# A change to a kernel

A Trainium2 kernel in raw Bass. Each change is traced through the code before it is run; then its result is given, and at the end why.

## The inputs

From the reference program:

~~~python
D_MODEL = 1024
BATCH = 1
SEQ = 2048
DEPTH = 2
CHUNK = 64
D_MIX = D_MODEL
HEAD_DIM = 64
ATT_WIDTH = D_MIX // 2
ATT_HEADS = ATT_WIDTH // HEAD_DIM
ATT_KV_HEADS = ATT_HEADS // 4
ATT_GROUP = ATT_HEADS // ATT_KV_HEADS
KV_WIDTH = ATT_KV_HEADS * HEAD_DIM
WINDOW = 128
WINDOW_CHUNKS = WINDOW // CHUNK
POOL_WIDTH = D_MIX // 4
POOL_WINDOWS = (2, 4, 8, 16)
POOL_GROUPS = len(POOL_WINDOWS)
POOL_GROUP_DIM = POOL_WIDTH // POOL_GROUPS
RET_WIDTH = D_MIX // 4
RET_HEADS = RET_WIDTH // HEAD_DIM
ROPE_BASE = 10000.0
IN_SIZES = (ATT_WIDTH, KV_WIDTH, KV_WIDTH, POOL_WIDTH, RET_WIDTH, RET_WIDTH, RET_WIDTH, RET_WIDTH)
D_IN = sum(IN_SIZES)
IN_SPLITS = [int(s) for s in np.cumsum(IN_SIZES)[:-1]]
N_EXPERTS = 32
N_EXPERT_GROUPS = 8
EXPERTS_PER_GROUP = N_EXPERTS // N_EXPERT_GROUPS
TOP_K = 2
D_EXPERT = D_MODEL // 2
EPS = 1e-6
kernel_name = "hybrid_swa_pool_retention_grouped_moe"
_drawn_inputs = setup_inputs
def setup_inputs(seed: int = 0) -> dict:
    key = jax.random.key(seed)
    ks = jax.random.split(key, 16)
    f32 = jnp.float32
    n = lambda k, shape, sc: jax.random.normal(k, shape, f32) * sc
    return {
        "x": n(ks[0], (BATCH, SEQ, D_MODEL), 1.0),
        "norm_mix": 1.0 + n(ks[1], (DEPTH, D_MODEL), 0.1),
        "w_in": n(ks[2], (DEPTH, D_MODEL, D_IN), D_MODEL ** -0.5),
        "q_norm": 1.0 + n(ks[3], (DEPTH, HEAD_DIM), 0.1),
        "k_norm": 1.0 + n(ks[4], (DEPTH, HEAD_DIM), 0.1),
        "sinks": n(ks[5], (DEPTH, ATT_HEADS), 0.5),
        "pool_w": n(ks[6], (DEPTH, POOL_GROUPS, POOL_GROUP_DIM, POOL_GROUP_DIM), POOL_GROUP_DIM ** -0.5),
        "pool_scale": 1.0 + n(ks[7], (DEPTH, POOL_WIDTH), 0.1),
        "w_out": n(ks[8], (DEPTH, D_MIX, D_MODEL), 0.5 * D_MIX ** -0.5),
        "norm_ffn": 1.0 + n(ks[9], (DEPTH, D_MODEL), 0.1),
        "router_w": n(ks[10], (D_MODEL, N_EXPERTS), D_MODEL ** -0.5),
        "router_b": n(ks[11], (N_EXPERTS,), 0.01),
        "w_gate": n(ks[12], (DEPTH, N_EXPERTS, D_MODEL, D_EXPERT), D_MODEL ** -0.5),
        "w_up": n(ks[13], (DEPTH, N_EXPERTS, D_MODEL, D_EXPERT), D_MODEL ** -0.5),
        "w_down": n(ks[14], (DEPTH, N_EXPERTS, D_EXPERT, D_MODEL), 0.5 * D_EXPERT ** -0.5),
    }
def setup_inputs(seed=0):
    import zlib
    import numpy as np
    out = dict(_drawn_inputs(seed))
    spreads = {}
    factors = {'sinks': 6.636}
    for name, (base, spread) in spreads.items():
        noise = np.random.default_rng([zlib.crc32(name.encode()), seed]).standard_normal(out[name].shape)
        drawn = base * np.exp(spread * noise) if base else spread * noise
        out[name] = __import__('jax').numpy.asarray(drawn.astype(out[name].dtype))
    for name, factor in factors.items():
        out[name] = (out[name] * factor).astype(out[name].dtype)
    return out
~~~

## The kernel

This version passes the check below. Parts that the changes do not touch are left out, as marked.

~~~python
from contextlib import ExitStack
import numpy as np
import concourse.bass as bass
from concourse import mybir
P = 128
SEQ, D, DEPTH = 2048, 1024, 2
TILES = SEQ // P
DC = D // P
DIN = 2048
HD = 64
QW, KVW, UW, RW = 512, 128, 256, 256
Q0, K0, V0 = 0, QW, QW + KVW
# ... lines 13 to 15 left out
NE, DE = 32, 512
FC = DE // P
NT = 168
WIDTHS = (P,) + (NT,) * 3 + (155,) * 3 + (150,) * 3 + (145,) + (140,) * 3 + (135,) * 3 + (130,) + (P,) * 14
# ... lines 20 to 26 left out
GMAX = max(GROUPS)
PIECE = D // 4
# ... lines 29 to 34 stand in the diff
ARENA = 26440
WINDOWS = (2, 4, 8, 16)
F32 = mybir.dt.float32
I32 = mybir.dt.int32
U32 = mybir.dt.uint32
ALU = mybir.AluOpType
ACT = mybir.ActivationFunctionType
X = mybir.AxisListType.X
CONSTS = {}
# ... lines 44 to 51 left out
def constant_arrays():
    c = np.zeros((P, NCONST), np.float64)
    def put(name, a):
        at, n = CONSTS[name]
# ... lines 56 to 71 left out
    put("slot0", np.tile(STRIDE * np.arange(NE), (P, 1)))
# ... lines 73 to 84 left out
    at = (np.arange(SEQ) % P + 1)[:, None]
    scale = np.concatenate([gamma[None] ** at, gamma[None] ** -at * HD ** -0.5], 1)
# ... lines 87 to 113 left out
def program(nc, x, small, w_in, w_out, w_gate, w_up, w_down, consts_d, rot_d, pads_d, out):
    hrows = nc.dram_tensor("hrows", (SEQ + PADS, D), F32).ap()
    table = nc.dram_tensor("table", (NE * STRIDE, 2), I32).ap()
    hpieces, opieces = (t.rearrange("t (a c) -> (t a) c", a=4) for t in (hrows, out))
    ohalves = out.rearrange("t (k c) -> (t k) c", k=2)
    with ExitStack() as ctx:
        def sb(name, cols, dt=F32):
            return ctx.enter_context(nc.sbuf_tensor(name, [P, cols], dt))
        def sem(name):
            return ctx.enter_context(nc.semaphore(name))
        bank = [ctx.enter_context(nc.psum_tensor(f"bank{i}", [P, 512], F32)) for i in range(8)]
        bA, bB, bC, bD, bE, bF, bIP0, bIP1 = bank
        bIP = [bIP0, bIP1]
        cst = sb("cst", NCONST)
        def const(name, p0=0, p1=P):
            at, n = CONSTS[name]
            return cst[p0:p1, at:at + n]
        ident, before, ones, causal = (const(n) for n in ("ident", "before", "ones", "causal"))
# ... lines 132 to 142 left out
        gffn8 = par[:, 572:580]
# ... lines 144 to 146 left out
        tab = sb("tab", NE * GMAX * 2, I32)[:, :].rearrange("p (i g c) -> p i g c", i=NE, g=GMAX)
        quarter = sb("quarter", GMAX, I32)
        tab0 = sb("tab0", 2, I32)
        row0 = sb("row0", 1, I32)
        order = sb("order", 32, I32)
        chosen = sb("chosen", 1, I32)
        keyed = sb("keyed", 32)
        stat = sb("stat", 64)
# ... lines 155 to 160 left out
        def part(phase, n):
            at = used[phase]
            used[phase] = at + n
            assert used[phase] <= ARENA, used
            return arena[:, at:at + n]
        xf, xq = part("mix", D), part("mix", D)
        xr = [part("mix", D) for _ in range(2)]
        hq, hT = part("mix", D), part("mix", D).rearrange("p (d n) -> p d n", d=DC)
        proj = [part("mix", DIN) for _ in range(2)]
        h2n, h2T = part("mix", D), part("mix", D).rearrange("p (d n) -> p d n", d=DC)
        sq, qn, kn = part("mix", 640), part("mix", 512), part("mix", 256)
        rivals = sq[:, 0:256].rearrange("p (g j k) -> p g j k", g=8, j=4)
        keys, hot_keys, ranks, count = sq[:, 0:32], sq[:, 32:96], sq[:, 96:98], sq[:, 98:102]
        rk = part("mix", 512)
        rtmp = part("mix", 1024).rearrange("p (n h d) -> p n h d", n=4, h=8)
        rt = [part("mix", 512).rearrange("p (n h d) -> p n h d", n=2, h=8) for _ in range(2)]
# ... lines 177 to 193 left out
        mixT = part("mix", D).rearrange("p (d n) -> p d n", d=DC)
        es, sc, bi, losses = (part("mix", 32) for _ in range(4))
        r32, oh1, oh2, pick, slots, junk = (part("mix", 32) for _ in range(6))
# ... lines 197 to 202 stand in the diff
        xT_all = [part("moe", DC * 32 * GMAX) for _ in range(2)]
        sgm_all, hTm_all = (part("moe", FC * NT) for _ in range(2))
        rows0 = xg[0][:, 0:D]
        piece = part("moe", NE * GMAX).bitcast(I32).rearrange("p (i g) -> p i g", i=NE)
        consts_full, pad_rows = sem("consts_full"), sem("pad_rows")
        par_full, wout_full = sem("par_full"), sem("wout_full")
        win_scaled = sem("win_scaled")
        win_full = [sem(f"win_full{n}") for n in range(4)]
        win0_full = [sem(f"win0_full{q}") for q in range(4)]
        xr_full, rt_full = ([sem(f"{n}_full{b}") for b in range(2)] for n in ("xr", "rt"))
        xf_full, xq_full = sem("xf_full"), sem("xq_full")
        x_stored, h_stored, table_clear = sem("x_stored"), sem("h_stored"), sem("table_clear")
        w_full = [[sem(f"w_full{g}{b}") for b in range(2)] for g in range(3)]
# ... lines 216 to 221 stand in the diff
        proj_psum, proj_ready = sem("proj_psum"), sem("proj_ready")
        qk_ready, rope_ready, pe_qkrT = sem("qk_ready"), sem("rope_ready"), sem("pe_qkrT")
        qkT_ready, rT_ready, pe_scores = sem("qkT_ready"), sem("rT_ready"), sem("pe_scores")
        neg_max, exp_done, probs_ready = sem("neg_max"), sem("exp_done"), sem("probs_ready")
        inner_ready, pe_h2T, h2T_ready, pe_router = sem("inner_ready"), sem("pe_h2T"), sem("h2T_ready"), sem("pe_router")
        pe_ykv, kvd_read, ysq_ready, z_ready = sem("pe_ykv"), sem("kvd_read"), sem("ysq_ready"), sem("z_ready")
        exp_gate, silu_ready, yc_ready = sem("exp_gate"), sem("silu_ready"), sem("yc_ready")
        pe_pT, pT_ready, maps_ready, pe_fold, fold_ready = sem("pe_pT"), sem("pT_ready"), sem("maps_ready"), sem("pe_fold"), sem("fold_ready")
# ... lines 230 to 233 left out
        hq_full, pe_parts, h2T_half, r2_ready, sumsq_2, h2n_ready = sem("hq_full"), sem("pe_parts"), sem("h2T_half"), sem("r2_ready"), sem("sumsq_2"), sem("h2n_ready")
# ... lines 235 to 241 left out
        x_turned, xT_ready = sem("x_turned"), sem("xT_ready")
        y_turned, y_scaled = sem("y_turned"), sem("y_scaled")
# ... lines 244 to 252 left out
        def xT_at(b, w):
            return xT_all[b].rearrange("p (n w) -> p n w", n=DC)[:, :, 0:w]
# ... lines 255 to 263 left out
        def wait_alone(e, s, value):
            e.wait_ge(s, value)
            e.sem_inc(passed, 1)
# ... lines 267 to 271 left out
        def experts(run):
            for i in range(NE):
                run(i, i // 2, i % 2, WIDTHS[i])
# ... lines 275 to 278 left out
        def read_rounds(e, l):
            wait_alone(e, rounds_ready, l + 1)
            return e.value_load(rounds[0:1, 0:1], min_val=1, max_val=ROUNDS)
        def rows(t):
            return bass.ds(t * P, P)
        @block.sync
        def _(e):
# ... lines 286 to 288 left out
            with e.Fori(0, DEPTH) as l:
# ... lines 290 to 320 left out
                with e.If(l > 0):
                    load_par()
                    wait_alone(e, x_adds, h0 * 2 + 1)
                    load_pieces(0)
                    load_x(xf, xf_full, 0)
                def rest():
                    load_win(3, 0, DC, win_full[3])
                    e.dma_start(wout[:, :, :], w_out[bass.ds(l, 1)].rearrange(
# ... lines 329 to 337 stand in the diff
                    t0 = l * TILES + s
                    wait_alone(e, x_new, t0 * 2)
                    e.dma_start(out[rows(s - 1), :], xr[1 - b]).then_inc(x_stored, 16)
                    if s < TILES - 1:
                        wait_alone(e, h2T_ready if s > 1 else hT_ready, t0 - 1 if s > 1 else t0 + 1)
                        wait_alone(e, x_stored, t0 * 16)
                        for a in range(4):
                            e.dma_start(hq[32 * a:32 * a + 32, :].rearrange("p (g c) -> p g c", g=4),
                                        out[rows(s - 1), PIECE * a:PIECE * a + PIECE].rearrange("(g s) c -> s g c", g=4)).then_inc(hq_full, 16)
# ... lines 347 to 359 stand in the diff
                        e.dma_start(rt[b].rearrange("p n h d -> p (n h d)"), rot_d[rows(s), :]).then_inc(rt_full[b], 16)
                        if has_next(s):
                            wait_alone(e, sumsq_f, t0 + 1)
# ... lines 363 to 365 left out
                        if tail:
                            wait_alone(e, x_stored, (t0 - 1) * 16)
# ... lines 368 to 372 left out
                def load_weights(i, b, n=None):
                    for g in range(2):
                        for k, w in enumerate((w_gate, w_up)):
                            src = w[bass.ds(l, 1), bass.ds(i, 1), :, :].rearrange("o u (p d) f -> p (o u d) f", d=DC)
                            e.dma_start(wexp[:, b, g, k * 2048:(k + 1) * 2048].rearrange("p (d f) -> p d f", d=4),
                                        src[:, 4 * g:4 * g + 4, :]).then_inc(w_full[g][b], 16)
                    if n is not None:
                        wait_alone(e, down_done, n + 1)
                    for k in range(2):
                        src = w_down[bass.ds(l, 1), bass.ds(i, 1), k * 256:(k + 1) * 256, :]
                        e.dma_start(wexp[:, b, 2, k * 2048:(k + 1) * 2048].rearrange("p (f c) -> p f c", f=2),
                                    src.rearrange("o u (f p) c -> p (o u f) c", p=P)).then_inc(w_full[2][b], 16)
# ... lines 385 to 396 left out
                R = read_rounds(e, l)
                with e.Fori(0, R) as r:
                    h = e.snap(halves)
                    wait_alone(e, x_adds, h * 2 + 1)
                    def expert(i, half, b, w):
                        n = h * 2 + i
                        wait_alone(e, gu_done, n * 2 + 2)
                        if i == 0:
                            first = e.value_load(order[0:1, 0:1], min_val=0, max_val=NE - 1)
                            slot = e.snap(first * STRIDE + r * w)
                            with e.If(r > 0):
                                load_table0(slot)
                        if i < NE - 1:
                            following = e.value_load(order[0:1, i + 1:i + 2], min_val=0, max_val=NE - 1)
                            load_table(i + 1, e.snap(following * STRIDE + r * WIDTHS[i + 1]), tab_full[(i + 1) % 4])
                        if i == 0:
# ... lines 413 to 419 stand in the diff
                    e.reg_add(halves, halves, NE // 2)
            wait_alone(e, x_adds, e.snap(halves) * 2 + 1)
# ... lines 422 to 428 stand in the diff
            for k in range(2):
                e.memset(v0w[k], 0.0)
# ... lines 431 to 437 left out
            e.tensor_copy(tab[:, :, :, 0], const("spare").unsqueeze(1).to_broadcast([P, NE, GMAX]))
            e.drain()
            halves = e.alloc_register("pool_halves")
# ... lines 441 to 446 stand in the diff
                    o = 1 - b
                    if back:
# ... lines 449 to 452 left out
                    if front:
# ... lines 454 to 456 left out
                        dst = rk.rearrange("p (h k d) -> p h k d", h=8, k=2)
# ... lines 458 to 490 left out
                        for ph, total in ((slice(0, 64), sums), (slice(64, P), sums2)):
# ... lines 492 to 495 left out
                            e.tensor_tensor(dT[b][ph], total[ph, :, 16:],
                                            const("per_window", ph.start, ph.stop).unsqueeze(2).to_broadcast([64, 2, P]), ALU.mult)
                        e.drain()
                        e.tensor_tensor(dT[b], dT[b], uT[:, :, 16:], ALU.subtract).then_inc(pool_ready, 1)
# ... lines 500 to 505 stand in the diff
                            e.indirect_dma_start(
                                table, bass.IndirectOffsetOnAxis(ap=sloti[b][:, k:k + 1].bitcast(U32), axis=0),
                                pay[b][:, 2 * k:2 * k + 2], None).then_inc(slots_written, 16)
                        wait_alone(e, slots_written, (t0 - 1) * 32)
                        e.nop().then_inc(slots_free, 1)
                steps(e, step)
# ... lines 512 to 519 stand in the diff
                        e.tensor_tensor(piece[:, i, 0:GROUPS[i]], tab[:, i, 0:GROUPS[i], 0], quarter[:, 0:GROUPS[i]], ALU.add)
                        if i == NE - 1:
                            for k in range(2):
                                e.tensor_scalar(piece[:, i, GMAX - 2 + k:GMAX - 1 + k], tab[:, i, GMAX - 1, 0:1], 0.5, float(k), ALU.mult, ALU.add)
# ... lines 524 to 538 stand in the diff
                        if i >= 2:
                            wait_alone(e, x_turned, h * 2 + i - 1)
                        for g in range(GATHERS[i]):
                            e.indirect_dma_start(xg[b][:, g * PIECE:(g + 1) * PIECE], None, hpieces, bass.IndirectOffsetOnAxis(
                                ap=piece[:, i, g:g + 1].bitcast(U32), axis=0)).then_inc(gathered[b], 16)
                    def add(i, b, w):
                        done = turn * TURN_PARTS + sum(PARTS[:i])
                        if i == NE - 1:
                            for k in range(2):
                                wait_alone(e, y_scaled, done + k + 1)
                                e.indirect_dma_start(ohalves, bass.IndirectOffsetOnAxis(
# ... lines 550 to 555 stand in the diff
                                                 ysb[b][:, 0:D], None, compute_op=ALU.add).then_inc(added, 16)
                        else:
# ... lines 558 to 562 left out
                        wait_alone(e, added, (turn * TURN_ADDS + sum(ADDS[:i + 1])) * 16)
                        e.nop().then_inc(x_adds, 1)
                    def expert(i, half, b, w):
                        gather(i, b, w)
                        if i >= 2:
                            add(i - 2, b, WIDTHS[i - 2])
# ... lines 569 to 574 left out
        def _(e):
            halves = e.alloc_register("act_halves")
            e.reg_mov(halves, 0)
            turns = e.alloc_register("act_turns")
# ... lines 579 to 581 left out
            with e.Fori(0, DEPTH) as l:
# ... lines 583 to 603 left out
                def step(s, b, front, back, tail):
# ... lines 605 to 626 left out
                    if back:
                        e.wait_ge(neg_max, t0)
                        for k in range(2):
                            for g in range(4):
                                n = 4 * k + g
                                a(pr[:, k, g], (bC, bD)[k][:, g * P:(g + 1) * P], ACT.Exp, bias=stat[:, 16 + n:17 + n],
                                  scale=1.0, accum_out=stat[:, 24 + n:25 + n])
# ... lines 634 to 642 left out
                    def router():
# ... lines 644 to 647 left out
                        a(es, bA[:, 256:288], ACT.Exp, scale=stat[:, 1:2]).then_inc(exp_router, 1)
                    def sumsq_new(s, o):
                        e.wait_ge(x_new, (l * TILES + s) * 2)
                        a(squares, xr[o], ACT.Square, accum_out=stat[:, 4:5]).then_inc(sumsq_2, 1)
                    def h2T_in():
                        e.wait_ge(pe_h2T, l * 2 + s - TILES + 1)
                        a(h2T[:, 4:8], bB[:, :].rearrange("p (d n) -> p d n", d=4), ACT.Copy).then_inc(h2T_half, 1)
                    if tail and not back:
# ... lines 656 to 661 stand in the diff
                            a(ysq[:, k], (bE, bF)[k][:, 256:384].rearrange("p (h e) -> p h e", h=2), ACT.Square)
                        e.drain().then_inc(ysq_ready, 1)
                    if front:
# ... lines 665 to 667 left out
                        a(rfb, bA[:, 384:512], ACT.Copy).then_inc(rfb_ready, 1)
# ... lines 669 to 678 left out
                    if front:
                        e.wait_ge(proj_psum, t0 * 4 + 4)
                        a(proj[b][:, 1536:2048], bIP1[:, :], ACT.Copy, scale=rf[b]).then_inc(proj_ready, 1)
                    if back:
                        e.wait_ge(pe_pv, t0)
# ... lines 684 to 700 stand in the diff
                            if i >= 2:
                                e.wait_ge(x_adds, h * 2 + i)
                            for k in range(2):
                                if k == 0:
                                    e.wait_ge(down_half, turn * TURN_ROWS + sum(BY_ROWS[:i + 1]))
                                else:
                                    e.wait_ge(down_done, h * 2 + i + 3)
                                a(ysb[b][:, 512 * k:512 * k + 512], (bF, bIP0)[k][:, :], ACT.Copy,
                                  scale=weight.bitcast(F32)).then_inc(y_scaled, 1)
                            e.drain().then_inc(y_turned, 1)
# ... lines 711 to 715 left out
                    def expert(i, half, b, w):
                        n = h * 2 + i
                        sgm = at_width(sgm_all, w)
                        if i > 0:
                            y_scale(i - 1, 1 - b)
                        e.wait_ge(gu_done, n * 2 + 5)
                        a(sgm[:, 0:2], bC[:, 0:3 * w].rearrange("p (k n) -> p k n", n=w)[:, 0::2], ACT.Silu).then_inc(silu_done, 1)
                        a(sgm[:, 2], gu_at(2, 0, w), ACT.Silu).then_inc(silu_done, 1)
                        e.wait_ge(gu_done, n * 2 + 6)
                        a(sgm[:, 3], gu_at(3, 0, w), ACT.Silu).then_inc(silu_done, 1)
# ... lines 726 to 730 left out
        def _(e):
# ... lines 732 to 757 left out
            def bc(ap, shape):
                return ap.to_broadcast(shape)
# ... lines 760 to 764 left out
            with e.Fori(0, DEPTH) as l:
# ... lines 766 to 769 left out
                v.tensor_copy(base[:, :], const("slot0"))
# ... lines 771 to 776 left out
                e.wait_ge(x_adds, e.snap(halves) * 2 + 1)
                hT_of(0)
                norm_front(l, 0, 0)
                def norm_2(s, o):
                    t0 = l * TILES + s
# ... lines 782 to 789 stand in the diff
                def add_x(s, o, k):
                    e.wait_ge(pe_oproj, (l * TILES + s - 1) * 2 + k + 1)
# ... lines 792 to 794 left out
                    v.tensor_tensor(xr[o][:, cols], xr[o][:, cols], bIP[k][:, :], ALU.add).then_inc(x_new, 1)
                def step(s, b, front, back, tail):
# ... lines 797 to 831 left out
                        e.drain().then_inc(neg_max, 1)
                    if tail and s != TILES:
# ... lines 834 to 839 stand in the diff
                        e.wait_ge(exp_gate, t0)
                        v.tensor_scalar(eg, eg, 1.0, None, ALU.add)
# ... lines 842 to 844 left out
                        v.tensor_tensor(sg, eg, proj[o][:, RG0:RG0 + RW], ALU.mult).then_inc(silu_ready, 1)
# ... lines 846 to 967 left out
                def place(l, s, b, bank=bE):
# ... lines 969 to 972 left out
                    v.tensor_copy(pay[b][:, :].rearrange("p (k c) -> p k c", k=2)[:, :, 0], tok[:, :])
                    e.drain()
# ... lines 975 to 980 stand in the diff
                    v.tensor_tensor_reduce(junk, oh2, slots, 1.0, 0.0, ALU.mult, ALU.add, slotf[:, 1:2])
# ... lines 982 to 987 stand in the diff
                    v.scalar_tensor_tensor(out=r32, in0=junk, scalar=32.0, in1=const("place32"), op0=ALU.mult, op1=ALU.add)
# ... lines 989 to 991 left out
                    v.scalar_tensor_tensor(out=junk, in0=r32, scalar=ranks[:, 0:1], in1=const("place32"),
# ... lines 993 to 999 stand in the diff
                    v.tensor_copy(chosen[:, :], ranks[:, 1:2]).then_inc(chosen_ready, 1)
                v.tensor_scalar(tok[:, :], bc(const("token"), [P, 2]), 4.0, None, ALU.mult)
                e.drain()
                steps(e, step)
                v.tensor_tensor(base[:, :], base[:, :], const("slot0"), ALU.subtract)
# ... lines 1005 to 1013 left out
                for k, what in enumerate((ranks[:, 0:1], const("token"))):
# ... lines 1015 to 1020 stand in the diff
                e.drain()
                v.tensor_tensor(junk, junk, const("per_width"), ALU.mult)
# ... lines 1023 to 1028 left out
                e.drain()
                v.tensor_reduce(count[:, 1:2], junk[:, 0:ROUNDS], X, ALU.add)
# ... lines 1031 to 1037 stand in the diff
                        xT = xT_at(b, w)
                        e.wait_ge(gathered[b], (turn * LANE_GATHERS[b] + lane_gathers_to(i)) * 16)
# ... lines 1040 to 1047 left out
                        v.tensor_tensor(xT, xT, bc(gffn8.unsqueeze(2), [P, DC, w]), ALU.mult).then_inc(xT_ready, 1)
                    def y_turn(i, n, b, w):
# ... lines 1050 to 1053 left out
                        for k, bk in enumerate((bF, bIP0, bIP1)):
                            m = 3 if k < 2 else 2
# ... lines 1056 to 1066 stand in the diff
                        if i >= 1 and not BY_ROWS[i - 1]:
                            y_turn(i - 1, n - 1, 1 - b, WIDTHS[i - 1])
                        e.wait_ge(silu_done, n * 3 + 1)
                        v.tensor_tensor(hTm[:, 0], sgm[:, 0], gu_at(0, 1, w), ALU.mult).then_inc(hid_ready, 1)
                        e.wait_ge(silu_done, n * 3 + 2)
                        v.tensor_tensor(hTm[:, 1:3], sgm[:, 1:3], bD[:, 0:3 * w].rearrange("p (k n) -> p k n", n=w)[:, 0::2],
                                        ALU.mult).then_inc(hid_ready, 1)
                        e.wait_ge(silu_done, n * 3 + 3)
                        v.tensor_tensor(hTm[:, 3], sgm[:, 3], gu_at(3, 1, w), ALU.mult).then_inc(hid_ready, 1)
                        if i < NE - 1:
                            x_in(i + 1, n + 1, 1 - b, WIDTHS[i + 1])
# ... lines 1078 to 1081 left out
        def _(e):
            halves = e.alloc_register("pe_halves")
            e.reg_mov(halves, 0)
            turns = e.alloc_register("pe_turns")
            e.reg_mov(turns, 0)
            mm = nc.tensor.matmul
# ... lines 1088 to 1090 left out
            with e.Fori(0, DEPTH) as l:
                e.wait_ge(y_turned, e.snap(halves) * 2 + 1)
                e.wait_ge(par_full, (l + 1) * 16)
                def step(s, b, front, back, tail):
# ... lines 1095 to 1196 left out
                    if back:
                        e.wait_ge(qkT_ready, t0)
                        for g in range(2):
                            for c in range(2):
                                for a in range(2):
                                    ph = slice(64 * a, 64 * a + 64)
                                    q = qT[ph, g, c].rearrange("p j n -> p (j n)")
                                    at = (2 * g + c) * P
                                    dst = (bC, bD)[a]
# ... lines 1206 to 1225 left out
                        project(t0 - 1, b, 1, (4, DC))
                    if tail and not back:
# ... lines 1228 to 1233 stand in the diff
                    if tail and s != TILES:
                        router_parts()
# ... lines 1236 to 1272 left out
                    if back:
# ... lines 1274 to 1276 left out
                        for g in range(2):
                            for c in range(2):
                                for a in range(2):
                                    ph = slice(64 * a, 64 * a + 64)
                                    val = (v0w[o] if c == 0 else proj[o][:, V0:V0 + KVW])[:, 64 * g:64 * g + 64]
                                    dst = bF[ph, :].rearrange("p (j n) -> p j n", j=4)[:, 2 * g:2 * g + 2, 64 * c:64 * c + 64]
# ... lines 1283 to 1295 left out
                    elif s == TILES:
# ... lines 1297 to 1299 left out
                        router_fold()
                        project(t0, o, 1, (2, DC))
# ... lines 1302 to 1326 stand in the diff
                        start = d == 0 and k == 0 and f != 1
                        return mm(gu_at(f, k, w), lhs, xT[:, d, 0:w], start=start, stop=(d == DC - 1), skip_group_check=True)
                    def expert(i, half, b, w):
                        n = h * 2 + i
                        hTm = at_width(hTm_all, w)
                        e.wait_ge(xT_ready, n + 1)
                        if i == 0:
                            wait_alone(e, xT_part, turn + 1)
                        wait_alone(e, w_full[0][b], (h + half + 1) * 32)
                        for d in range(4):
                            for k in range(2):
                                for f in range(FC):
                                    hidden(b, f, k, d, w)
                        wait_alone(e, w_full[1][b], (h + half + 1) * 32)
                        for f in range(FC):
                            for k in range(2):
                                for d in range(4, DC):
                                    j = hidden(b, f, k, d, w)
                            if f >= 2:
                                j.then_inc(gu_done, 1)
                        e.wait_ge(y_turned, n + 1)
                        wait_alone(e, w_full[2][b], (h + half + 1) * 32)
                        if BY_ROWS[i]:
                            for f, k in ((0, 0), (1, 0), (0, 1), (1, 1), (2, 0), (3, 0), (2, 1), (3, 1)):
                                if k == 0 and f != 2:
                                    wait_alone(e, hid_ready, n * 3 + (1, 2, 2, 3)[f])
                                columns = wexp[:, b, 2, f * D:f * D + D].rearrange("p (d a j) -> p a d j", d=DC, a=4)
                                j = mm((bF, bIP0)[k][:, :], hTm[:, f, 0:w], columns[:, 2 * k:2 * k + 2], start=(f == 0), stop=(f == FC - 1))
                                if f == FC - 1:
                                    j.then_inc(down_done if k else down_half, 1)
                            return
                        for f in range(FC):
                            if f != 2:
                                wait_alone(e, hid_ready, n * 3 + (1, 2, 2, 3)[f])
                            for d in range(DC):
                                lhs = wexp[:, b, 2, f * D + d * P:f * D + d * P + P]
# ... lines 1363 to 1369 stand in the diff
def kernel(**inputs):
    import concourse.bacc as bacc
# ... lines 1372 to 1376 left out
    arrays.update((name, by_quarters(inputs[name], 2)) for name in ("w_gate", "w_up"))
# ... lines 1378 to 1386 left out
~~~

## The check

Each version is built for the chip and then run in the instruction-level simulator with its race detector on. The run must end, and the outputs must be finite and agree with the reference within bounds. A version can fail by a data race, a semaphore race, a deadlock, NaN or inf, wrong values, a read of memory that it has not written, or a refusal by the build. The simulator fills memory that was never written with NaN and refuses most reads of bytes that still belong to an earlier tile.

## Change 1, to the kernel above

~~~diff
--- before.py
+++ after.py
@@ -29,6 +29,7 @@
 ROUNDS = -(-SEQ // NT)
 STRIDE = ROUNDS * NT
 PADS = 512
+PAD_STORES = 2 * (PADS // P) + 2
 EPS = 1e-6
 BIG = 1e30
 FIRST = 4096
@@ -197,6 +198,9 @@
         g2, g2n = part("mix", 16).rearrange("p (g k) -> p g k", g=8), part("mix", 16).rearrange("p (g k) -> p g k", g=8)
         g8 = [part("mix", 8) for _ in range(6)]
         slotf = part("mix", 2)
+        first_hot, first_pick, first_at = part("mix", 32), part("mix", 32), part("mix", 2)
+        spots = [rt[0].rearrange("p n h d -> p (n h d)")[:, P * k:P * k + P] for k in range(2)]
+        by_column = [proj[0][:, D * k:D * k + D] for k in range(2)]
         sloti = [sb(f"sloti{b}", 2, I32) for b in range(2)]
         pay = [sb(f"pay{b}", 4, I32) for b in range(2)]
         xg, ysb = ([part("moe", GMAX * PIECE) for _ in range(2)] for _ in range(2))
@@ -216,6 +220,7 @@
         tab_full = [sem(f"tab_full{j}") for j in range(4)]
         slots_written, added = sem("slots_written"), sem("added")
         gathered = [sem(f"gathered{b}") for b in range(2)]
+        early_in, spots_ready, pe_numbers, columns_ready = sem("early_in"), sem("spots_ready"), sem("pe_numbers"), sem("columns_ready")
         tab0_in, rows0_in, chosen_ready, down_half = sem("tab0_in"), sem("rows0_in"), sem("chosen_ready"), sem("down_half")
         pe_rows0, xT_part = sem("pe_rows0"), sem("xT_part")
         sumsq_f, rf_ready, hT_ready = sem("sumsq_f"), sem("rf_ready"), sem("hT_ready")
@@ -329,9 +334,10 @@
                         "o (d p) c -> p (o d) c", p=P)).then_inc(wout_full, 16)
                     with e.If(l == 0):
                         wait_alone(e, x_adds, 1)
-                        for k in range(PADS // P):
+                        for k in range(-2, PADS // P):
                             e.dma_start(hrows[SEQ + k * P:SEQ + (k + 1) * P, :], h2n).then_inc(pad_rows, 16)
-                            e.dma_start(out[SEQ + k * P:SEQ + (k + 1) * P, :], h2n).then_inc(pad_rows, 16)
+                            if k >= 0:
+                                e.dma_start(out[SEQ + k * P:SEQ + (k + 1) * P, :], h2n).then_inc(pad_rows, 16)
                     e.dma_start(table.rearrange("(p n) k -> p (n k)", p=P),
                                 pads_d.rearrange("(p n) k -> p (n k)", p=P)).then_inc(table_clear, 16)
                 def store_x(s, b):
@@ -347,13 +353,18 @@
                 def step(s, b, front, back, tail):
                     t0 = l * TILES + s
                     if s == TILES:
+                        wait_alone(e, slots_written, (t0 - 2) * 32)
+                        wait_alone(e, chosen_ready, l + 1)
+                        chosen0 = e.value_load(chosen[0:1, 0:1], min_val=0, max_val=NE - 1)
+                        e.dma_start(tab[:, 0, 0, :], table[bass.ds(e.snap(chosen0 * STRIDE), P), :]).then_inc(early_in, 16)
                         wait_alone(e, proj_psum, (l + 1) * TILES * 4)
-                        wait_alone(e, chosen_ready, l + 1)
-                        load_weights(e.value_load(chosen[0:1, 0:1], min_val=0, max_val=NE - 1), 0)
+                        load_weights(chosen0, 0)
                         store_x(TILES - 1, 1 - b)
                     if tail:
                         wait_alone(e, h2n_ready, t0 - 1)
-                        e.dma_start(hrows[rows(s - 2), :], h2n).then_inc(h_stored, 16)
+                        if s == TILES:
+                            wait_alone(e, rows0_in, h0 // (NE // 2) * 16 + 16)
+                        e.dma_start(hrows[rows(s - 2), :], h2n if s <= TILES else hq).then_inc(h_stored, 16)
                     if front:
                         if tail:
                             wait_alone(e, rope_ready, t0 - 1)
@@ -413,7 +424,6 @@
                             with e.If(r > 0):
                                 wait_alone(e, down_done, n + 1)
                                 load_weights(first, b)
-                            wait_alone(e, x_turned, h * 2 + 1)
                         else:
                             load_weights(e.value_load(order[0:1, i:i + 1], min_val=0, max_val=NE - 1), b, n)
                     experts(expert)
@@ -422,7 +432,7 @@
             e.wait_ge(x_stored, DEPTH * TILES * 16)
             e.wait_ge(h_stored, DEPTH * TILES * 16)
             e.wait_ge(table_clear, DEPTH * 16)
-            e.wait_ge(pad_rows, PADS // P * 32)
+            e.wait_ge(pad_rows, PAD_STORES * 16)
         @block.gpsimd
         def _(e):
             e.memset(h2n, 0.0)
@@ -441,6 +451,11 @@
             e.reg_mov(halves, 0)
             turns = e.alloc_register("pool_turns")
             e.reg_mov(turns, 0)
+            def fetch_rows(slots0):
+                e.tensor_scalar(row0[:, :], slots0, 0.25, None, ALU.mult)
+                e.drain()
+                e.indirect_dma_start(rows0, None, hrows, bass.IndirectOffsetOnAxis(
+                    ap=row0[:, 0:1].bitcast(U32), axis=0)).then_inc(rows0_in, 16)
             with e.Fori(0, DEPTH) as l:
                 def step(s, b, front, back, tail):
                     t0 = l * TILES + s
@@ -500,6 +515,11 @@
                         e.drain()
                     if isinstance(s, int) and s == 1:
                         wait_alone(e, table_clear, (l + 1) * 16)
+                    if s == TILES:
+                        wait_alone(e, early_in, (l + 1) * 16)
+                        wait_alone(e, h_stored, (t0 - 2) * 16)
+                        wait_alone(e, sumsq_f, (l + 1) * TILES)
+                        fetch_rows(tab[:, 0, 0, 0:1])
                     if tail:
                         wait_alone(e, slots_ready, t0 - 1)
                         for k in range(2):
@@ -512,8 +532,8 @@
                 R = read_rounds(e, l)
                 wait_alone(e, h_stored, (l + 1) * TILES * 16)
                 wait_alone(e, x_stored, (l + 1) * TILES * 16)
-                e.wait_ge(pad_rows, PADS // P * 32)
-                with e.Fori(0, R):
+                e.wait_ge(pad_rows, PAD_STORES * 16)
+                with e.Fori(0, R) as r:
                     h = e.snap(halves)
                     turn = e.snap(turns)
                     def pieces(i):
@@ -524,15 +544,11 @@
                         elif BY_ROWS[i]:
                             e.tensor_scalar(piece[:, i, GMAX - 1:GMAX], tab[:, i, GMAX - 1, 0:1], 0.25, None, ALU.mult)
                         e.drain()
-                    def gather_rows(turn):
-                        wait_alone(e, tab0_in, turn * 16 + 16)
-                        e.tensor_scalar(row0[:, :], tab0[:, 0:1], 0.25, None, ALU.mult)
-                        e.drain()
-                        e.indirect_dma_start(rows0, None, hrows, bass.IndirectOffsetOnAxis(
-                            ap=row0[:, 0:1].bitcast(U32), axis=0)).then_inc(rows0_in, 16)
                     def gather(i, b, w):
                         if i == 0:
-                            gather_rows(turn)
+                            with e.If(r > 0):
+                                wait_alone(e, tab0_in, turn * 16 + 16)
+                                fetch_rows(tab0[:, 0:1])
                             return
                         wait_alone(e, tab_full[i % 4], (turn * tables_to(NE - 4 + i % 4) + tables_to(i)) * 16)
                         pieces(i)
@@ -550,6 +566,11 @@
                                     ap=piece[:, i, GMAX - 2 + k:GMAX - 1 + k].bitcast(U32), axis=0), ysb[b][:, 512 * k:512 * k + 512], None,
                                     compute_op=ALU.add).then_inc(added, 16)
                         elif BY_ROWS[i]:
+                            if i == 0:
+                                wait_alone(e, tab0_in, turn * 16 + 16)
+                                wait_alone(e, rows0_in, turn * 16 + 16)
+                                e.tensor_scalar(row0[:, :], tab0[:, 0:1], 0.25, None, ALU.mult)
+                                e.drain()
                             wait_alone(e, y_scaled, done + 2)
                             row = row0[:, 0:1] if i == 0 else piece[:, i, GMAX - 1:GMAX]
                             e.indirect_dma_start(out, bass.IndirectOffsetOnAxis(ap=row.bitcast(U32), axis=0),
@@ -656,6 +677,11 @@
                         h2T_in()
                     if tail and s != TILES:
                         router()
+                    if tail and not back:
+                        own = xr[1 - TILES % 2]
+                        a(by_column[1].rearrange("p (d a i) -> p a d i", a=4, d=DC), own.rearrange("p (a d i) -> p a d i", a=4, d=DC),
+                          ACT.Copy, scale=stat[:, 5:6]).then_inc(columns_ready, 1)
+                        a(hq, own, ACT.Copy, scale=stat[:, 5:6]).then_inc(h2n_ready, 1)
                     if back:
                         e.wait_ge(pe_ykv, t0)
                         for k in range(2):
@@ -684,17 +710,26 @@
                         a(mixT[:, 0:4].rearrange("p j n -> p (j n)"), bF[:, :], ACT.Copy).then_inc(attn_ready, 1)
                         if s == TILES:
                             router()
+                            e.wait_ge(h2n_ready, t0 - 1)
+                            a(by_column[0].rearrange("p (d a i) -> p a d i", a=4, d=DC), h2n.rearrange("p (a d i) -> p a d i", a=4, d=DC),
+                              ACT.Copy).then_inc(columns_ready, 1)
                         if s != TILES - 1:
                             sumsq_new(s, o)
                 steps(e, step)
+                def rows0_in_columns(turn):
+                    e.wait_ge(pe_rows0, turn + 1)
+                    for d in range(4, DC):
+                        a(xT_at(0, P)[:, d], bD[:, (d - 4) * P:(d - 3) * P], ACT.Copy, scale=gffn8[:, d:d + 1])
+                    e.drain().then_inc(xT_part, 1)
+                rows0_in_columns(e.snap(turns))
                 R = read_rounds(e, l)
-                with e.Fori(0, R):
+                wait_alone(e, h_stored, (l + 1) * TILES * 16)
+                wait_alone(e, x_stored, (l + 1) * TILES * 16)
+                with e.Fori(0, R) as r:
                     h = e.snap(halves)
                     turn = e.snap(turns)
-                    e.wait_ge(pe_rows0, turn + 1)
-                    for d in range(4, DC):
-                        a(xT_at(0, P)[:, d], bB[:, (d - 4) * P:(d - 3) * P], ACT.Copy, scale=gffn8[:, d:d + 1])
-                    e.drain().then_inc(xT_part, 1)
+                    with e.If(r > 0):
+                        rows0_in_columns(turn)
                     def y_scale(i, b):
                         if BY_ROWS[i]:
                             weight = tab0[:, 1:2] if i == 0 else tab[:, i, GMAX - 1, 1:2]
@@ -782,8 +817,10 @@
                     e.wait_ge(sumsq_2, t0)
                     rstd(stat[:, 5:6], stat[:, 4:5], D)
                     v.tensor_scalar(stat[:, 1:2], stat[:, 5:6], -1.0, None, ALU.mult).then_inc(r2_ready, 1)
+                    if s == TILES:
+                        return
                     if isinstance(s, int) and s == 1:
-                        e.wait_ge(pad_rows, PADS // P * 32)
+                        e.wait_ge(pad_rows, PAD_STORES * 16)
                     else:
                         e.wait_ge(h_stored, (t0 - 1) * 16)
                     v.tensor_scalar(h2n, xr[o], stat[:, 5:6], None, ALU.mult).then_inc(h2n_ready, 1)
@@ -834,6 +871,8 @@
                         h2T_in()
                         if not back:
                             norm_2(TILES, 1 - TILES % 2)
+                            e.wait_ge(pe_numbers, l + 1)
+                            spot(0)
                     if s == TILES:
                         add_x(TILES - 1, b, 1)
                     if back:
@@ -975,6 +1014,8 @@
                     e.wait_ge(pe_rank, t0 - 1)
                     v.tensor_tensor(slots, bank[:, 384:416], base[:, :], ALU.add)
                     e.drain()
+                    if s == TILES + 1:
+                        spot(1)
                     v.tensor_tensor(base[:, :], bank[:, 416:448], base[:, :], ALU.add)
                     v.tensor_tensor_reduce(junk, oh1, slots, 1.0, 0.0, ALU.mult, ALU.add, slotf[:, 0:1])
                     e.drain()
@@ -982,6 +1023,14 @@
                     e.drain().then_inc(rank_read, 1)
                     v.tensor_copy(sloti[b][:, :], slotf).then_inc(slots_ready, 1)
                     v.tensor_scalar(tok[:, :], tok[:, :], float(4 * P), None, ALU.add)
+                def spot(k):
+                    v.tensor_tensor(first_pick, first_hot, pick, ALU.mult)
+                    e.drain()
+                    v.scalar_tensor_tensor(out=r32, in0=slots, scalar=1.0, in1=first_pick, op0=ALU.add, op1=ALU.mult)
+                    e.drain()
+                    v.tensor_reduce(first_at[:, 1:2], r32, X, ALU.add)
+                    e.drain()
+                    v.tensor_scalar(spots[k], bF[:, 0:P], first_at[:, 0:1], first_at[:, 1:2], ALU.add, ALU.is_equal).then_inc(spots_ready, 1)
                 def choose():
                     v.tensor_tensor(junk, const("slot0"), base[:, :], ALU.subtract)
                     e.drain()
@@ -993,7 +1042,9 @@
                                            op0=ALU.is_equal, op1=ALU.mult)
                     v.scalar_tensor_tensor(out=keyed[:, :], in0=r32, scalar=ranks[:, 0:1], in1=const("first"),
                                            op0=ALU.is_equal, op1=ALU.mult)
-                    e.drain()
+                    v.tensor_scalar(first_hot, r32, ranks[:, 0:1], None, ALU.is_equal)
+                    e.drain()
+                    v.tensor_tensor_reduce(r32, first_hot, const("slot0"), 1.0, 0.0, ALU.mult, ALU.add, first_at[:, 0:1])
                     v.tensor_reduce(ranks[:, 1:2], junk, X, ALU.add)
                     v.tensor_tensor(keyed[:, :], keyed[:, :], const("keys"), ALU.add)
                     e.drain()
@@ -1015,6 +1066,13 @@
                     v.scalar_tensor_tensor(out=hot_keys[:, 32 * k:32 * k + 32], in0=const("place32"), scalar=ranks[:, 1:2],
                                            in1=bc(what, [P, 32]), op0=ALU.is_equal, op1=ALU.mult)
                 e.drain().then_inc(keys_ready, 1)
+                def rows0_in_columns(turn):
+                    xT0 = xT_at(0, P)
+                    e.wait_ge(pe_rows0, turn + 1)
+                    v.tensor_tensor(xT0[:, 0:4], bC[:, :].rearrange("p (d n) -> p d n", d=4),
+                                    bc(gffn8[:, 0:4].unsqueeze(2), [P, 4, P]), ALU.mult).then_inc(xT_ready, 1)
+                    e.drain().then_inc(x_turned, 1)
+                rows0_in_columns(e.snap(turns))
                 e.wait_ge(pe_order, l + 1)
                 v.tensor_copy(order[:, :], bB[:, 32:64])
                 v.tensor_scalar(junk, bB[:, 0:32], 1.0 / 32, None, ALU.mult)
@@ -1031,7 +1089,8 @@
                 e.drain()
                 v.tensor_copy(rounds[:, :], count[:, 1:2]).then_inc(rounds_ready, 1)
                 R = read_rounds(e, l)
-                with e.Fori(0, R):
+                wait_alone(e, h_stored, (l + 1) * TILES * 16)
+                with e.Fori(0, R) as r:
                     h = e.snap(halves)
                     turn = e.snap(turns)
                     def x_in(i, n, b, w):
@@ -1056,11 +1115,8 @@
                             y = ysb[b][:, 0:g * PIECE].rearrange("p (g d r) -> p d g r", g=g, d=DC)
                             v.transpose(y[:, 3 * k:3 * k + m], windows(bk, 0, m, w, w))
                         e.drain().then_inc(y_turned, 1)
-                    xT0 = xT_at(0, P)
-                    e.wait_ge(pe_rows0, turn + 1)
-                    v.tensor_tensor(xT0[:, 0:4], bA[:, :].rearrange("p (d n) -> p d n", d=4),
-                                    bc(gffn8[:, 0:4].unsqueeze(2), [P, 4, P]), ALU.mult).then_inc(xT_ready, 1)
-                    e.drain().then_inc(x_turned, 1)
+                    with e.If(r > 0):
+                        rows0_in_columns(turn)
                     def expert(i, half, b, w):
                         n = h * 2 + i
                         sgm, hTm = at_width(sgm_all, w), at_width(hTm_all, w)
@@ -1228,6 +1284,7 @@
                         e.wait_ge(x_new, (t0 - 1) * 2)
                         e.wait_ge(kvd_read, t0 - 1)
                         h2T_turn(b)
+                        mm(bF[:, 0:P], ones, causal, start=True, stop=True).then_inc(pe_numbers, 1)
                     chunk(1)
                     if first:
                         fold(1)
@@ -1302,25 +1359,32 @@
                         rank(t0)
                     elif tail:
                         if not back:
+                            rows_turn(e.snap(turns))
+                            add_spots(0)
                             e.wait_ge(rank_read, t0 - 1)
                             rank(t0)
+                            add_spots(1).then_inc(pe_rows0, 1)
+                def rows_turn(turn):
+                    wait_alone(e, rows0_in, turn * 16 + 16)
+                    for d in range(DC):
+                        dst = (bC, bD)[d // 4][:, d % 4 * P:d % 4 * P + P]
+                        for a in range(4):
+                            at = a * PIECE + d * 32
+                            j = mm(dst[32 * a:32 * a + 32], rows0[:, at:at + 32], ident, start=(d % 4 == 0), stop=True,
+                                   skip_group_check=True)
+                    return j
+                def add_spots(k):
+                    e.wait_ge(columns_ready, l * 2 + k + 1)
+                    e.wait_ge(spots_ready, l * 2 + k + 1)
+                    for d in range(DC):
+                        j = mm((bC, bD)[d // 4][:, d % 4 * P:d % 4 * P + P], by_column[k][:, d * P:d * P + P], spots[k], start=False, stop=True, skip_group_check=True)
+                    return j
                 steps(e, step)
                 e.wait_ge(keys_ready, l + 1)
                 mm(bB[:, 0:64], ones, hot_keys[:, :], start=True, stop=True).then_inc(pe_order, 1)
-                R = read_rounds(e, l)
                 e.wait_ge(x_new, (l + 1) * TILES * 2)
                 wait_alone(e, rank_read, (l + 1) * TILES + 1)
-                with e.Fori(0, R):
-                    h = e.snap(halves)
-                    turn = e.snap(turns)
-                    e.wait_ge(y_turned, h * 2 + 1)
-                    wait_alone(e, rows0_in, turn * 16 + 16)
-                    for d in range(DC):
-                        dst = (bA, bB)[d // 4][:, d % 4 * P:d % 4 * P + P]
-                        for a in range(4):
-                            at = a * PIECE + d * 32
-                            j = mm(dst[32 * a:32 * a + 32], rows0[:, at:at + 32], ident, start=True, stop=True)
-                    j.then_inc(pe_rows0, 1)
+                def turn_of(h, turn):
                     def hidden(b, f, k, d, w):
                         xT = xT_at(b, w)
                         lhs = wexp[:, b, d // 4, k * 2048 + d % 4 * 512 + f * P:k * 2048 + d % 4 * 512 + f * P + P]
@@ -1363,7 +1427,18 @@
                                 dst = (bF, bIP0, bIP1)[d // 3][:, (d % 3) * w:(d % 3) * w + w]
                                 j = mm(dst, lhs, hTm[:, f, 0:w], start=(f == 0 and d % 3 == 0), stop=(f == FC - 1), skip_group_check=True)
                         j.then_inc(down_done, 1)
-                    experts(expert)
+                    return expert
+                turn_of(e.snap(halves), e.snap(turns))(0, 0, 0, WIDTHS[0])
+                R = read_rounds(e, l)
+                with e.Fori(0, R) as r:
+                    h, turn = e.snap(halves), e.snap(turns)
+                    expert = turn_of(h, turn)
+                    with e.If(r > 0):
+                        e.wait_ge(y_turned, h * 2 + 1)
+                        rows_turn(turn).then_inc(pe_rows0, 1)
+                        expert(0, 0, 0, WIDTHS[0])
+                    for i in range(1, NE):
+                        expert(i, i // 2, i % 2, WIDTHS[i])
                     e.reg_add(halves, halves, NE // 2)
                     e.reg_add(turns, turns, 1)
 _SMALL = ["norm_mix", "norm_ffn", "q_norm", "k_norm", "sinks", "pool_w", "pool_scale", "router_w", "router_b"]
~~~

### Trace

1. The hunks, in order.
 - `PAD_STORES` = 2·4+2 = 10.
 - New mix parts `first_hot`, `first_pick`, `first_at`. `spots` aliases `rt[0]`, `by_column` aliases `proj[0]`.
 - New semaphores `early_in`, `spots_ready`, `pe_numbers`, `columns_ready`.
 - Sync: zero stores also cover hrows tiles 14 and 15. At s == TILES it reads an early table into `tab[:, 0, 0, :]`. The tile 14 store waits `rows0_in`, the tile 15 store comes from `hq`, and one `x_turned` wait goes.
 - Pool: `fetch_rows` runs at s == TILES. `gather(0)` fetches only for r > 0. `add(0)` recomputes `row0` after `tab0_in`.
 - ScalarE: fills `by_column` and `hq`. `rows0_in_columns` leaves the loop and reads bD.
 - VectorE: `spot(0)`, `spot(1)`, `first_hot`; `rows0_in_columns` reads bC.
 - TensorE: counts into bF, `rows_turn` into bC/bD, `add_spots`; expert 0 runs before the rounds are read.

2. Pad stores. `range(-2, 4)` gives six hrows stores and four `out` stores, ten in all, which matches `PAD_STORES * 16` at each of the three waits. The first h2n write (s == 1) waits for them, and real tiles reach hrows only after `h2n_ready`. That orders the zero stores before the real ones.

3. Early table, l = 0, s = 16, t0 = 16. Sync waits `slots_written` ≥ 14·32, so tiles 0 to 13 are in the table. Could Pool write tile 14's slots during this read? Pool waits `early_in` 16 before its tail writes, so it cannot. Pool's `h_stored` ≥ 14·16 covers rows 0 to 13. Sync holds the tile 14 store behind `rows0_in` (`h0 // (NE // 2) * 16 + 16` = 16). In that cycle Pool needs only stores from step 15, so the printed waits show no deadlock.

4. `rows0` is the first part of moe. Where moe starts in the arena is in unprinted lines; if at zero, `rows0` lies on `xf`. The wait `sumsq_f, (l + 1) * TILES` is the same kind of guard that a reload of `xf` uses, so the last tile's read is covered.

5. Rows not yet stored. `by_column[0]` holds tile 14 from `h2n` (ScalarE waits `h2n_ready` 15), and `by_column[1]` holds tile 15 as `xr[1]` times the rstd in `stat[:, 5:6]`. ScalarE's wait for that rstd lies in the router's unprinted lines. Layout: column d·128+a·32+i is source a·256+d·32+i; `rows_turn` puts source a·256+d·32+i at partition 32a+i of block d. These agree.

6. `spots`: for a chosen token `first_at[:, 1]` is slot+1, and it is compared with the column count plus the expert's base. An unchosen token gives 0, below any count of at least 1. The count relies on `causal` having column sums 1 to 128; its definition is left out.

7. PSUM accumulation. `rows_turn` starts at d % 4 == 0 for each a, so each quadrant of bC and bD is cleared once. Later d find clear bits and overwrite. The `add_spots` matmuls have `start=False`; the Trainium skill states that a set has_written bit makes them add, and all four quadrants are set on all 512 columns by then. The sums are right.

8. Counts and overwrites. `columns_ready` and `spots_ready` rise by two per layer, with PE waits l·2+1 and l·2+2. `h2n_ready` gets 15 from VectorE and the 16th from ScalarE, which had already waited for 15. `xT_at(0, P)` may overlap `by_column`, but `pe_rows0` rises on the last `add_spots` matmul. Both readers of bC and bD signal (`xT_ready`, `xT_part`) before `hidden` writes the bank again.

9. `hq` and `xr[1]` are still being stored when the expert phase starts. ScalarE waits for full `h_stored` and `x_stored` before its loop; VectorE waits `h_stored`, and its first `y_turn` follows `gathered`, which Pool issues after `x_stored`. Those overlaps are covered.

10. The moved `tab0_in` wait. Old chain in every round: Pool `wait_alone(e, tab0_in, turn * 16 + 16)`, then gather, `rows0_in`, PE, `pe_rows0`, ScalarE. Everything behind `pe_rows0` therefore had `tab0` landed. New r = 0: `fetch_rows(tab[:, 0, 0, 0:1])` waits `early_in`, not `tab0_in`. `gather(0)` skips its wait under `e.If(r > 0)`. Who still reads `tab0` in round 0?

11. Two readers. Pool's `add(0)` now has its own `tab0_in` wait, so its row indices are safe. ScalarE's `y_scale(0)` uses `weight = tab0[:, 1:2] if i == 0`, and the lines that follow directly are `if i >= 2:` (not taken) then `down_half` and `down_done`. There is no `tab0_in`.

12. Does another wait imply it, with l = 0, r = 0, turn 0, h 0? `y_scale(0, 0)` runs at the head of expert 1.
 - ScalarE has passed `pe_rows0` 1 (early path), `rounds_ready`, `h_stored`, `x_stored` and `gu_done`. None is raised by the `tab0` load.
 - `down_half` and `down_done` come from PE's expert 0. That needs `xT_ready` and `xT_part` (early path), `w_full[..][0]`, `y_turned` and `hid_ready`. VectorE's multiplies for expert 0 precede its `x_in(1)`, so even the `tab_full[1]` chain does not enter.
 - Pool's new `tab0_in` wait is in `add(0)`, whose signal `x_adds` ScalarE awaits only for i ≥ 2.

13. Could queue order supply it? The table load and the others are DMAs from sync. The Trainium skill says that DMA completion is not FIFO per issuing engine and that only the full increment shows landed data, so an earlier issue alone does not stand in for `tab0_in`, and of the sync DMAs behind ScalarE's waits here none is seen to be issued after the round 0 load. The round 0 load itself is in unprinted sync lines, but its result must be the final table, after tiles 14 and 15, so it cannot be covered by `early_in`.

14. For r > 0 the old chain survives: `fetch_rows(tab0...)` after `tab0_in`, then `rows0_in`, then `pe_rows0`. Only round 0 of each layer is open.

15. Remaining: the removed sync `x_turned` wait. Printed lines still gate expert 1's weights, in round 0 by `rounds_ready` (in `read_rounds`) and in later rounds by `gu_done` and `down_done`, and the readers of its tables by their own semaphores. No reader is seen to lose protection.

16. Weighing. The early gather, the zeroed tail rows and the spot additions hold together. The fault is ScalarE's read of `tab0[:, 1:2]` as the scale in round 0: the DMA write of `tab0` and that read have no order, since `tab0_in` was dropped from the chain behind `pe_rows0` and restored only on Pool. In time the load probably lands first, so values could be right, but a race detector should report the pair on any schedule. Forecast: a data race on `tab0`.

Verdict before the run: it fails with a data race (chance of passing: 12 in 100).

### Result

The version failed with a data race.

~~~text
RaceCondition: Single-core race (core 0)
READ(tab0) without proper synchronization with prior op WRITE(tab0) that updates tab0_in to 16, but this READ only waited on tab0_in >= 0. The prior op is SDMA packets on HWDGE queue of SP (qSPDynamicHW) engines 0,1,2,3,4,5,6,7,8,9,10,11,12,13,14,15 (#228 on engine 0).
Prior Instruction I-1067 :  SP DMACopy out=[dt.int32@tab0_set:[[2, 128], [1, 2]], R64[SP_bcreg0_lo:SP_bcreg0_hi]] in=[dt.int32@table_set:R[SP_tmp_1065][[2, 128], [1, 2]], R64[SP_bcreg0_lo:SP_bcreg0_hi]] queue=qSPDynamicHW mode=Copy oob_is_err=True cce_op=AluOpType.bypass single_packet=False ant_dge_precooked=True  update:S[tab0_in]+=16
Current Instruction I-7114 : ACT Activation wait:S[down_half]>=R[Activation_tmp_7111] out=[dt.float32@arena_set+3072:[[26440, 128], [1, 512]]] in=[dt.float32@bank5_set:[[512, 128], [1, 512]], 0, dt.float32@tab0_set+1:[[2, 128], [1, 1]], 0] func=ActivationFunctionType.Copy  update:S[y_scaled]++1
~~~

## Trying a fix

Steps 10 to 13 found it. I-1067 is the SP load that raises `tab0_in` to 16. I-7114 is the `y_scale(0)` activation behind `down_half`, reading `tab0_set+1` with `tab0_in` waited only to 0. ScalarE needs `turn * 16 + 16` before that read.

~~~diff
--- before.py
+++ after.py
@@ -734,4 +734,6 @@
                         if BY_ROWS[i]:
                             weight = tab0[:, 1:2] if i == 0 else tab[:, i, GMAX - 1, 1:2]
+                            if i == 0:
+                                wait_alone(e, tab0_in, turn * 16 + 16)
                             if i >= 2:
                                 e.wait_ge(x_adds, h * 2 + i)
~~~

ScalarE now holds both `tab0` activations until the full count of its own turn, the count that Pool's `add(0)` uses. The next increment is issued only after `x_adds`, which follows `y_scaled` and hence this wait, so no semaphore race is expected. A deadlock is unlikely, since the round 0 load likely precedes sync's loop. What remains is a second fault later in the experts or in layer 1 that the early stop hid. Chance of passing: 82 in 100.

The patched version passed the check.

The passing run confirms that ScalarE's wait removes the reported race and that no second fault stops this check, though the patched version was not run on a chip. The patch cures the fault: the full count orders the load before the read. It keeps the early gather. The forecast's place for the round 0 load was a guess at left-out lines. The printed code shows no other read of `tab0` left without the full count.

## Why change 1 failed

The deciding rule is from the Trainium skill's page on DMA: completion is not FIFO per issuing engine, and only the full increment shows that the data has landed. Before the change, `gather_rows(turn)` waited for that increment in every round, and the gather, `rows0_in` and `pe_rows0` carried the order to ScalarE. A chip is exposed too: with the load late, the scale would be stale bytes. How often that happens was not measured.

The trace in hindsight. Steps 10, 11 and 12 decided it, and they hold: the lost chain, the bare read, and the search that found no other wait to stand in.

Step 13 rested on unprinted sync lines for the load; the message confirms an SP copy from `table` into `tab0`. Steps 4, 5 and 6 left the arena start, the router's wait and `causal` to lines not printed. The patched version's pass settles those doubts for the check, along with steps 3, 7 and 8 on deadlock and bank sums, not for the chip.

To carry over. When a wait on a DMA semaphore is made conditional or moved to another engine, list every engine that reads the loaded buffer and check, for the trips that now skip it, that each still reaches the full count directly or through a chain.
